# A change to a kernel

A Trainium2 kernel in raw Bass. Each change is traced through the code before it is run; then its result is given, and at the end why.

## The inputs

From the reference program:

~~~python
D_MODEL = 1024
BATCH = 1
SEQ = 512
DEPTH = 2
N_EVEN = (DEPTH + 1) // 2
N_ODD = DEPTH // 2
NORM_EPS = 1e-6
RG_WIDTH = D_MODEL
RG_HEADS = 8
RG_HEAD_DIM = RG_WIDTH // RG_HEADS
RG_CONV = 4
RG_C = 8.0
RG_CONV_LEFT = 2
SC_WIDTH = D_MODEL
SC_CONV = 3
SC_CONV_LEFT = 1
EVEN_IN = 2 * RG_WIDTH + 4 * SC_WIDTH
EVEN_MIX = RG_WIDTH + SC_WIDTH
GLA_HEADS = 4
GLA_KEY = D_MODEL // 2
GLA_VAL = D_MODEL
GLA_DK = GLA_KEY // GLA_HEADS
GLA_DV = GLA_VAL // GLA_HEADS
GLA_RANK = 16
GLA_NORMALIZER = 16.0
GLA_CHUNK = 64
ODD_IN = 2 * GLA_KEY + 2 * GLA_VAL + 2 * GLA_RANK
N_A_LAYERS = DEPTH // 2
N_B_LAYERS = DEPTH - N_A_LAYERS
HEAD_DIM = 64
SB_HEADS = D_MODEL // HEAD_DIM
NSA_HEADS = D_MODEL // HEAD_DIM
NSA_KV_HEADS = 4
NSA_GROUP = NSA_HEADS // NSA_KV_HEADS
N_BRANCHES = 3
ROPE_DIMS = HEAD_DIM // 4
ROPE_THETA = 500000.0
D_FF = -(-8 * D_MODEL // (3 * 256)) * 256
Q_BLOCK = 128
SEL_Q_BLOCK = 64
CMP_BLOCK = 32
CMP_STRIDE = 16
CMP_HIDDEN = 4 * HEAD_DIM
SEL_BLOCK = 64
def setup_inputs(seed=0):
    out = dict(first_inputs(seed))
    for name, value in second_inputs(seed + 1).items():
        if name != "x":
            out[name + "_2"] = value
    return out
def setup_inputs(seed=0):
    import zlib
    import numpy as np
    out = dict(_drawn_inputs(seed))
    spreads = {}
    factors = {'rg_gate_b': 8.0,
     'ffn1_norm_2': 8.0,
     'mix_norm_2': 6.218,
     'ffn2_norm_2': 8.0,
     'kv_norm_2': 8.0,
     'nsa_k_norm_2': 8.0,
     'cmp_pos_k_2': 8.0,
     'cmp_pos_v_2': 36.208,
     'nsa_q_norm_2': 8.0}
    for name, (base, spread) in spreads.items():
        noise = np.random.default_rng([zlib.crc32(name.encode()), seed]).standard_normal(out[name].shape)
        drawn = base * np.exp(spread * noise) if base else spread * noise
        out[name] = __import__('jax').numpy.asarray(drawn.astype(out[name].dtype))
    for name, factor in factors.items():
        out[name] = (out[name] * factor).astype(out[name].dtype)
    return out
~~~

## The kernel

This version passes the check below. Parts that the changes do not touch are left out, as marked.

~~~python
from contextlib import ExitStack
import numpy as np
import concourse.bass as bass
from concourse import mybir
F32 = mybir.dt.float32
BF16 = mybir.dt.bfloat16
F32R = mybir.dt.float32r
U32 = mybir.dt.uint32
ACT = mybir.ActivationFunctionType
ALU = mybir.AluOpType
AX = mybir.AxisListType.X
P = 128
# ... lines 13 to 15 left out
TT = T // P
EPS = 1e-6
RG_HEADS = 8
GLA_HEADS, GLA_DK, GLA_DV, GLA_RANK, GLA_CHUNK = 4, 128, 256, 16, 64
# ... lines 20 to 46 left out
CONSTS = [
# ... lines 48 to 50 left out
    ("pos_k", 16), ("pos_v", 16), ("eps", 1), ("valid", 4), ("ones", 128),
# ... lines 52 to 71 left out
updates_done states_done o_done o_scaled o_turned o_wide mix_first
# ... lines 73 to 81 left out
ODD_BANK = [6, 7, 0, 1, 2, 4, 5, 6]
# ... lines 83 to 86 left out
EVEN_BANK = [0, 1, 2, 4, 5, 6, 7, 0]
def build(nc, x_in, consts_in, gates_in, weights, out):
    ctx = ExitStack()
    with ctx:
        sem = {}
# ... lines 92 to 135 left out
        eps = con("eps")
# ... lines 137 to 168 left out
        def update_of(step, d):
            odd = (step + d) % 2
            return ps[:, step // 2 % 2 * 2 + odd, step % 2 * GLA_DV:(step % 2 + 1) * GLA_DV]
# ... lines 172 to 176 left out
        def square_act(act, s, t, src):
# ... lines 178 to 182 left out
            return nc.scalar.activation(square_bank(s, t), src, ACT.Square).then_inc(sem["square_ready"], 1)
# ... lines 184 to 190 left out
        def high_x_act(act, f, t):
            nc.scalar.activation(hi[:, t, :], res[:, t, :], ACT.Identity, scale=con("g_" + f)[:, t:t + 1])\
# ... lines 193 to 226 left out
        def rinv_act(act, s):
            if not s.endswith("post"):
                act.preload_act_table_set(LOG_SET)
            if s in TOKENS:
                act.wait_ge(sem["token_sums"], TOKENS.index(s) + 1)
                nc.scalar.activation(troot, ps[:, TOKEN_BANK, 0:2 * TT:2], ACT.Ln, bias=eps, scale=1.0 / D)\
                    .then_inc(sem["token_root"], 1)
            if s in ROWS:
                act.wait_ge(sem["sumsq_ready"], ROWS.index(s) + 1)
                nc.scalar.activation(root[:, :], ps[:, SUM_BANK, :], ACT.Ln, bias=eps, scale=1.0 / D)\
                    .then_inc(sem["root_ready"], 1)
            act.drain()
            if s in ROWS:
                nc.scalar.activation(rinv[:, :], root[:, :], ACT.Exp, scale=-0.5).then_inc(sem["rinv_ready"], 1)
            if s in TOKENS:
                nc.scalar.activation(rtok, troot, ACT.Exp, scale=-0.5).then_inc(sem["token_rinv"], 1)
# ... lines 243 to 281 left out
        def product(bank, j, kt, x_hi, x_lo, wait_tile=None, first_k=0, last_k=None):
            for k in range(first_k, kt if last_k is None else last_k):
                if wait_tile is not None:
                    wait_tile(k)
                w = slice(k * P, (k + 1) * P)
                nc.tensor.matmul(bank, w_hi[:, j % 2, w], x_hi[:, k, :], start=(k == 0), stop=False)
                nc.tensor.matmul(bank, w_hi[:, j % 2, w], x_lo[:, k, :], start=False, stop=False)
                mm = nc.tensor.matmul(bank, w_lo[:, j % 2, w], x_hi[:, k, :], start=False, stop=(k == kt - 1))
            if last_k is None:
                mm.then_inc(sem["slots_used"], 1)
        def token_product(pe, name, g, bank, halves=None, between={}):
            for j in range(RING):
                pe.wait_ge(sem["w_ready"], ready(name, RING * g + j + 1))
                for k2 in range(2):
                    k = 2 * j + k2
                    w = slice(k2 * 512, (k2 + 1) * 512)
                    if halves is not None:
                        halves[0](k)
                    for t in range(TT):
                        tok = slice(t * P, (t + 1) * P)
                        o = ps[:, bank + t, :]
# ... lines 303 to 306 left out
                    for t in range(TT):
                        tok = slice(t * P, (t + 1) * P)
                        mm = nc.tensor.matmul(ps[:, bank + t, :], lo[:, k, tok], w_hi[:, j % 2, w], start=False,
# ... lines 310 to 348 left out
        v_o = r.tiles(TT, GLA_HEADS * GLA_DV)
# ... lines 350 to 353 left out
        tb = r.tiles(2)
# ... lines 355 to 361 left out
        ssum, slog, sinv = r.take(TT), r.take(TT), r.take(TT)
        assert r.at <= FREE
        st = [[st_0[:, 0, :], st_0[:, 1, :]], [qk_o[:, 0, :], qk_o[:, 4, :]]]
        on_o = [qk_o[:, (1, 5)[t // 2], t % 2 * GLA_DV:(t % 2 + 1) * GLA_DV] for t in range(TT)]
# ... lines 366 to 372 left out
        states = [[r.take(GLA_DV) for n in range(GLA_NCH - 1)] for d in range(2)]
# ... lines 374 to 395 left out
        SB_BANK = [4, 0, 2]
# ... lines 397 to 448 left out
        zmx, bias, psm, coef = (r.take(16).rearrange("p (b i e) -> p b i e", b=4, i=2) for _ in range(4))
# ... lines 450 to 503 left out
        def _(pe):
# ... lines 505 to 509 left out
            def first_products():
                for o, k in ([(0, k) for k in range(5)] + [(1, 0), (0, 5), (1, 1), (0, 6), (1, 2), (0, 7)]
# ... lines 512 to 514 left out
                    w = slice(k * P, (k + 1) * P)
# ... lines 516 to 558 left out
            for n, (m, k) in enumerate(EVEN_OUT):
# ... lines 560 to 569 left out
                bank = ps[:, EVEN_BANK[m], :]
                w = slice(n % 8 * P, (n % 8 + 1) * P)
                j = n // 8 % 2
                x_hi = hi[:, k, :] if k < DT else lo[:, k - DT, :]
                nc.tensor.matmul(bank, w_hi[:, j, w], x_hi, start=(k == EVEN_K[0]), stop=False)
                nc.tensor.matmul(bank, w_lo[:, j, w], x_hi, start=False, stop=False)
                mm = nc.tensor.matmul(bank, w_hi[:, j, w], y_lo[:, k, :], start=False, stop=(k == EVEN_K[-1]))
# ... lines 577 to 583 left out
            def keep_busy(bank, read):
                pe.wait_ge(sem["y_moved"], read)
                for n in range(20):
                    nc.tensor.matmul(ps[:, bank, 0:3 * P], ident_1, masks[:, 0:3 * P], start=True, stop=True)
# ... lines 588 to 600 left out
            for k in range(DT):
                c = slice(k * 32, (k + 1) * 32)
# ... lines 603 to 606 left out
            w_gate = w_gate_r[:, :].rearrange("p (h d c) -> p h d c", h=GLA_HEADS, d=2)
# ... lines 608 to 618 left out
            def gla_scores(h):
                pe.wait_ge(sem["qk_scaled"], h + 1)
                pe.wait_ge(sem["gate_read"], min(h + 2, GLA_HEADS))
                if h == GLA_HEADS - 1:
                    pe.wait_ge(sem["scores_masked"], h)
                for d in range(2):
                    for t in range(TT):
                        c = slice(t * P, (t + 1) * P)
                        mm = nc.tensor.matmul(ps[:, 6 + d, c], k_in[:, d, c], gq_3[h % 3][:, d, c], start=True, stop=True)
                mm.then_inc(sem["scores_done"], 1)
            def gla_keys(h):
                pe.wait_ge(sem["qk_scaled"], h + 1)
                if h == 0:
                    pe.wait_ge(sem["proj_copied"], 2)
                elif h == 1:
                    pe.wait_ge(sem["kst_copied"], 1)
                else:
                    pe.wait_ge(sem["o_wide"], 2 * (h - 1))
                for d in range(2):
                    for t in range(TT):
                        c = slice(t * P, (t + 1) * P)
                        mm = nc.tensor.transpose(ps[:, 4 + d, c], k_st[:, d, c], ident)
                mm.then_inc(sem["kst_turned"], 1)
            def gla_updates(h, pair):
                if pair >= 2:
                    pe.wait_ge(sem["states_done"], 4 * h + pair - 1)
                else:
                    pe.wait_ge(sem["kst_copied"], h + 1)
                    if h == 0:
                        pe.wait_ge(sem["proj_copied"], (6, 8)[pair])
                        pe.wait_ge(sem["v_copied"], 2 * TT)
                    else:
                        pe.wait_ge(sem["states_done"], 4 * h + pair - 1)
                for step in (2 * pair, 2 * pair + 1)[0:GLA_NCH - 1 - 2 * pair]:
                    for d in range(2):
                        n = step if d == 0 else GLA_NCH - 1 - step
                        low = GLA_CHUNK * (n % 2)
                        rows = slice(low, low + GLA_CHUNK)
                        mm = nc.tensor.matmul(update_of(step, d), kstn[rows, d, n // 2 * P:(n // 2 + 1) * P],
                                              v_o[rows, n // 2, h * GLA_DV:(h + 1) * GLA_DV], start=True, stop=True)
                mm.then_inc(sem["updates_done"], 1)
            def gla_out(h):
                pe.wait_ge(sem["scores_masked"], h + 1)
                pe.wait_ge(sem["kst_copied"], min(h + 2, GLA_HEADS))
                if h == GLA_HEADS - 1:
                    pe.wait_ge(sem["o_wide"], 2 * h)
                pe.wait_ge(sem["states_done"], 4 * h + 4)
                for t in range(TT):
                    c = slice(t * P, (t + 1) * P)
                    cols = slice(t % 2 * GLA_DV, (t % 2 + 1) * GLA_DV)
                    for d in range(2):
                        nc.tensor.matmul(ps[:, 4 + t // 2, cols], st[h % 2][d][:, c], v_o[:, t, h * GLA_DV:(h + 1) * GLA_DV],
                                         start=(d == 0), stop=False, skip_group_check=True)
                    for d in range(2):
                        for half in range(2):
                            n = 2 * t + half
                            if n == (0 if d == 0 else GLA_NCH - 1):
                                continue
# ... lines 677 to 683 stand in the diff
                    for t in range(TT):
                        mm = nc.tensor.transpose(ps[:, 4 + e, t * P:(t + 1) * P], on_o[t][:, e * P:(e + 1) * P], ident)
                mm.then_inc(sem["o_turned"], 1)
            pe.wait_ge(sem["r_moved"], DT)
            token_product(pe, "odd_v2", 0, 0, between={1: lambda: gla_gates(0)})
            for j in range(DT):
                if j == 0:
                    gla_gates(1)
                if j == 2:
                    pe.wait_ge(sem["v_copied"], 2 * TT)
                if j == 4:
                    gla_scores(0)
                    gla_keys(0)
                    pe.wait_ge(sem["proj_copied"], 4)
                if j == 6:
                    gla_gates(2)
                pe.wait_ge(sem["w_ready"], ready("odd_qk", j + 1))
                product(ps[:, (4, 5, 0, 1, 0, 1, 2, 3)[j], :], j, DT, hi, lo)
            gla_scores(1)
            gla_updates(0, 0)
            gla_updates(0, 1)
            gla_updates(0, 2)
            gla_updates(0, 3)
            gla_keys(1)
            def odd_out(n0, n1):
                for n in range(n0, n1):
                    m, k = ODD_OUT[n]
                    if n % 8 == 0:
                        pe.wait_ge(sem["w_ready"], ready("odd_out", n // 8 + 1))
                    if n == 0:
                        pe.wait_ge(sem["scores_masked"], GLA_HEADS)
                    if m in (0, 2):
                        pe.wait_ge(sem["mix_low"], k + 1)
                    if (m, k) == (DT - 1, 0):
                        pe.wait_ge(sem["y_moved"], DT + 1)
                    if n == len(ODD_OUT) - 2:
                        post_sums_pe(pe, "odd_post", False)
                    bank = ps[:, ODD_BANK[m], :]
                    w = slice(n % 8 * P, (n % 8 + 1) * P)
                    j = n // 8 % 2
                    nc.tensor.matmul(bank, out_hi[:, j, w], hi[:, k, :], start=(k == 0), stop=False)
                    nc.tensor.matmul(bank, out_hi[:, j, w], lo[:, k, :], start=False, stop=False)
                    mm = nc.tensor.matmul(bank, out_lo[:, j, w], hi[:, k, :], start=False, stop=(k == DT - 1))
                    if n % 8 == 7:
                        mm.then_inc(sem["slots_used"], 1)
                        if k == DT - 1:
# ... lines 730 to 732 left out
            for h in range(GLA_HEADS):
                if h == GLA_HEADS - 1:
                    odd_out(3, 12)
                gla_out(h)
                if h + 1 < GLA_HEADS:
# ... lines 738 to 741 left out
                if h + 3 < GLA_HEADS:
                    gla_gates(h + 3)
                if h == GLA_HEADS - 2:
                    odd_out(0, 3)
                gla_turn(h)
                if h + 1 < GLA_HEADS:
                    gla_updates(h + 1, 2)
                    gla_updates(h + 1, 3)
                if h + 2 < GLA_HEADS:
# ... lines 751 to 755 left out
            def ffn_pe(which, layer, nth, stats=True, between=None):
                ffn = f"{which}_{layer}"
                tile_ready = x_ready(pe, ffn)
                for half, n in enumerate(HALVES):
# ... lines 760 to 771 left out
                    if half == 0 and ffn == "ffn1_0":
                        high_ready, low_ready = halves_ready(pe, ffn)
                        for j in range(RING):
                            pe.wait_ge(sem["w_ready"], ready(name, j + 1))
                            for k in (2 * j, 2 * j + 1):
                                high_ready(k)
                                for m in range(RING):
                                    w = slice((k % 2 * RING + m) * P, (k % 2 * RING + m + 1) * P)
# ... lines 780 to 782 left out
                                for m in range(RING):
                                    w = slice((k % 2 * RING + m) * P, (k % 2 * RING + m + 1) * P)
# ... lines 785 to 827 left out
            def sb_scores(s):
                p, x = s // 3, s % 3
                bank = SB_BANK[x]
# ... lines 831 to 836 left out
                for i, t in enumerate(SB_TILES[x]):
                    for e in range(2):
                        nc.tensor.matmul(ps[:, bank + e, SB_AT[t]:SB_AT[t] + P], ident_1, sb_neg_1,
                                         start=(i == 0), stop=False, skip_group_check=True)
                for t in SB_TILES[x]:
                    for e in range(2):
                        rows = slice(64 * e, 64 * e + 64)
                        mm = nc.tensor.matmul(ps[:, bank + e, SB_AT[t]:SB_AT[t] + T - t * P],
# ... lines 845 to 847 left out
            def sb_later(s):
                p, x = s // 3, s % 3
                bank = SB_BANK[x]
                for part, made in ((sp_hi, "sp_high"), (sp_lo, "sp_ready")):
                    for e in range(2):
                        pe.wait_ge(sem[made], 2 * s + e + 1)
                        for t in SB_TILES[x]:
                            for t2 in range(t, TT):
                                x2 = (2, 1, 0, 0)[t2]
                                col = SB_AT[t] + (t2 - t) * P
                                mm = nc.tensor.matmul(ps[:, bank + e, col:col + T - t2 * P],
# ... lines 859 to 927 left out
            def cmp_rest(j):
# ... lines 929 to 945 left out
                elif j == 3:
# ... lines 947 to 949 left out
                    for pair in range(2):
                        mm = nc.tensor.transpose(ps[:, 6, pair * N_CMP:(pair + 1) * N_CMP],
                                                 kcn[0:N_CMP, pair * P:(pair + 1) * P], ident[0:N_CMP, 0:N_CMP])
# ... lines 953 to 987 left out
            def nsa_scores(s):
# ... lines 989 to 995 left out
                if kind == NSA_KINDS - 1:
                    for t in range(TT):
                        for e in range(2):
                            rows = slice(64 * e, 64 * e + 64)
# ... lines 1000 to 1004 left out
                else:
                    for i, (br, t, at) in enumerate(NSA_PARTS[kind]):
                        for e in range(2):
                            rows = slice(64 * e, 64 * e + 64)
# ... lines 1009 to 1080 left out
        def _(act):
# ... lines 1082 to 1086 left out
            nc.scalar.activation(lt[:, 1, :], lt[:, 0, :], ACT.Exp, scale=-1.0).then_inc(sem["log_ready"], 1)
            for k in range(DT):
                act.wait_ge(x_landed[k], 16)
                nc.scalar.activation(plain_hi[:, k, :], res[:, k, :], ACT.Identity, scale=con("g_even_pre")[:, k:k + 1])\
# ... lines 1091 to 1094 left out
            nc.scalar.activation(rinv_even, root[:, :], ACT.Exp, scale=-0.5).then_inc(sem["rinv_copied"], 1)
            def even_act(i, jj, c=None):
# ... lines 1097 to 1116 left out
                for d in range(2):
                    nc.scalar.activation(rg[d], ps[:, 4 + 2 * d, :], ACT.Sigmoid, bias=par[:, 2 * d:2 * d + 1])
                    a = nc.scalar.activation(ig[:, d, :], ps[:, 5 + 2 * d, :], ACT.Sigmoid,
                                             bias=par[:, 2 * d + 1:2 * d + 2])
# ... lines 1121 to 1124 left out
                for d in range(2):
                    nc.scalar.activation(ag[:, d, :], rg[d], ACT.Exp, scale=nsp_c[:, jj, d:d + 1])
                for d in range(2):
                    a = nc.scalar.activation(hg[d], rg[d], ACT.Tanh, scale=nsp_c[:, jj, d:d + 1])
# ... lines 1129 to 1132 left out
                for d in range(2):
                    act.wait_ge(sem["factor_ready"], 4 * i + (2 * jj + d + 1))
                    nc.scalar.activation(rg[d], tg[d], ACT.Sqrt, scale=-1.0).then_inc(sem["root_b_ready"], 1)
# ... lines 1136 to 1148 left out
            def move_y(y, s, done, wait):
                for m in range(DT):
                    if m == DT - 1:
                        act.preload_act_table_set(LOG_SET)
                        nc.scalar.activation(root[:, :], wait(m), ACT.Square).then_inc(sem["square_ready"], 1)
                    bank = wait(m)
                    nc.scalar.activation(y[:, m, :], bank, ACT.Copy)
                    if m < DT - 1:
                        square_act(act, s, m, bank)
# ... lines 1158 to 1172 left out
                return ps[:, ODD_BANK[m], :]
            move_y(ytmp, "even_post", 0, even_y)
            square_behind("odd_pre", RES["even_out"])
            rinv_act(act, "odd_pre")
            def move_v(name, g, bank, dst):
                act.wait_ge(sem["slots_used"], used(name, RING * (g + 1)))
                for t in range(TT):
                    nc.scalar.activation(dst[:, t, :], ps[:, bank + t, :], ACT.Identity, scale=rtok[:, t:t + 1])\
                        .then_inc(sem["v_copied"], 1)
            act.wait_ge(sem["token_rinv"], TOKENS.index("odd_pre") + 1)
            move_v("odd_v", 0, 0, v_o[:, :, 0:512])
            for m in range(DT):
                act.wait_ge(sem["proj_scaled"], m + 1)
                nc.scalar.activation(r_o[:, m, :], ps[:, (4 + m) % 8, :], ACT.Silu).then_inc(sem["r_moved"], 1)
            act.preload_act_table_set(LOG_SET)
            act.wait_ge(sem["lr_copied"], 1)
            for rows in (0, 64):
                a = nc.scalar.activation(lr_t[rows:rows + 32, :], lr_f[0:32, :], ACT.Copy)
            a.then_inc(sem["lr_high"], 1)
            gate_bias = con("gla_bias")
            def gla_logs(h):
                act.wait_ge(sem["gate_done"], h + 1)
                if h > 0:
                    act.wait_ge(sem["cum_ready"], h)
                for d in range(2):
                    a = nc.scalar.activation(gq_3[h % 3][:, d, :], ps[:, 6 + d, :], ACT.Identity, bias=gate_bias[:, 2 * h + d:2 * h + d + 1])
                a.then_inc(sem["gate_read"], 1)
                act.drain()
                nc.scalar.activation(tb[:, :, :], gq_3[h % 3][:, :, :], ACT.Abs)
                act.drain()
                nc.scalar.activation(tb[:, :, :], tb[:, :, :], ACT.Exp, scale=-1.0)
                act.drain()
                nc.scalar.activation(tb[:, :, :], tb[:, :, :], ACT.Ln, bias=1.0).then_inc(sem["gate_log"], 1)
            def gla_exps(h):
                act.wait_ge(sem["cum_ready"], h + 1)
                nc.scalar.activation(k_st[:, :, :], k_st[:, :, :], ACT.Exp, scale=1.0 / 16).then_inc(sem["exps_ready"], 1)
                if h > 0:
                    act.wait_ge(sem["scores_done"], h)
                nc.scalar.activation(k_in[:, :, :], tb[:, :, :], ACT.Exp, scale=-1.0 / 16).then_inc(sem["exps_ready"], 1)
                nc.scalar.activation(gq_3[h % 3][:, :, :], tb[:, :, :], ACT.Exp, scale=1.0 / 16).then_inc(sem["exps_ready"], 1)
                act.drain()
            def gla_kst(h):
                act.wait_ge(sem["kst_turned"], h + 1)
                if h == 0:
                    act.wait_ge(sem["slots_used"], used("odd_qk", DT))
                for d in range(2):
# ... lines 1219 to 1238 stand in the diff
                    act.wait_ge(sem["o_wide"], 2 * h + e + 1)
                    nc.scalar.activation(hi[:, 2 * h + e, :], hn[h % 2][e], ACT.Copy).then_inc(sem["mix_high"], 1)
            gla_logs(0)
            move_v("odd_v2", 0, 0, v_o[:, :, 512:1024])
            gla_exps(0)
            gla_logs(1)
            gla_exps(1)
            gla_logs(2)
            gla_kst(0)
            gla_kst(1)
            gla_exps(2)
            for h in range(GLA_HEADS):
                gla_norm(h)
                if h + 3 < GLA_HEADS:
                    gla_logs(h + 3)
                if h + 2 < GLA_HEADS:
                    gla_kst(h + 2)
                if h + 1 < GLA_HEADS:
                    gla_high(h)
                if h + 3 < GLA_HEADS:
                    gla_exps(h + 3)
            gla_high(GLA_HEADS - 1)
            move_y(ytmp_o, "odd_post", DT, odd_y)
            square_behind("ffn1_0", RES["odd_out"])
            def ffn_act(which, layer, nth, stats=True, after=None):
                if stats:
                    rinv_act(act, f"{which}_{layer}")
                for half, n in enumerate(HALVES):
                    before = FT * nth + HALVES[0] * half
                    def hidden(i, banks, order=(0, 1)):
                        for nth, j in enumerate(order):
                            act.wait_ge(sem["gate_scaled"], 2 * i + (before + nth + 1))
                            gate = ps[:, banks[j], :]
                            nc.scalar.activation(gate, gate, ACT.Silu).then_inc(sem["silu_done"], 1)
                            act.wait_ge(sem["hidden_wide"], 2 * i + (before + nth + 1))
                            nc.scalar.activation(hid_hi[:, 2 * i + j, :], wide[:, j, :], ACT.Copy)\
                                .then_inc(sem["hidden_high"], 1)
                    peeled = 2 if (which, layer, half) == ("ffn1", 0, 0) else 0
                    if peeled:
                        hidden(0, (0, 2), (1, 0))
                        hidden(1, (4, 2))
                    with act.Fori(0, n // 2 - peeled) as i:
                        hidden(i + peeled if peeled else i, (0, 2))
                if after:
                    for t in range(DT):
                        finish_act(act, after, t, RES[f"{which}_{layer}"] + DT + t)
# ... lines 1285 to 1290 left out
            def sb_logs(s):
# ... lines 1292 to 1298 left out
                nc.scalar.activation(l, l, ACT.Exp, scale=-1.0)
            def sb_weights(s):
# ... lines 1301 to 1304 left out
                nc.scalar.activation(wb[:, s % 2, :, 0:SB_COLS[x]], ps[:, SB_BANK[x]:SB_BANK[x] + 2, 0:SB_COLS[x]], ACT.Exp)\
                    .then_inc(sem["w_done"], 1)
            for s in range(SB_STEPS + 2):
# ... lines 1308 to 1311 left out
                if s < SB_STEPS:
                    l = lg_of(s)
                    act.drain()
                    nc.scalar.activation(l, l, ACT.Ln, bias=1.0).then_inc(sem["log_done"], 1)
# ... lines 1316 to 1319 left out
            for c in range(2):
                pos = con("pos_k" if c == 0 else "pos_v")
                act.wait_ge(sem["c_moved"], 2 * c + 2)
                for m in range(16):
                    op = nc.scalar.activation(xb[:, c, m, :].rearrange("p (g n) -> p g n", g=KV_HEADS),
                                              x2[:, c, :, 2 * m:2 * m + 16 * (N_CMP - 1) + 1:16], ACT.Identity,
                                              bias=pos[:, m:m + 1])
# ... lines 1327 to 1329 left out
            for t in range(TT):
                if t >= 2:
                    act.wait_ge(sem["k_sums"], t - 1)
                nc.scalar.activation(kk[:, t, :], ps[:, 4 + t, :], ACT.Identity, scale=rtok[:, t:t + 1])
                nc.scalar.activation(ksq[:, t % 2, :], ps[:, 4 + t, :], ACT.Square, scale=rtok[:, t:t + 1])
                act.drain().then_inc(sem["k_squares"], 1)
            act.wait_ge(sem["k_sums"], TT)
            nc.scalar.activation(kroot[:, :, :], kss[:, :, :], ACT.Sqrt, bias=eps, scale=1.0 / HD).then_inc(sem["k_roots"], 1)
# ... lines 1338 to 1354 left out
            nc.scalar.activation(kcsq[0:N_CMP, :], ps[0:N_CMP, 5, 0:256], ACT.Square).then_inc(sem["kc_squares"], 1)
            nc.scalar.activation(v_c[0:N_CMP, :], ps[0:N_CMP, 5, 256:512], ACT.Copy)
            act.wait_ge(sem["kc_sums"], 1)
            nc.scalar.activation(kcroot[0:N_CMP, :], kcs[0:N_CMP, :], ACT.Sqrt, bias=eps[0:N_CMP, :], scale=1.0 / HD)\
                .then_inc(sem["kc_root"], 1)
            ffn_act("ffn1", 1, 2, stats=False, after="mix_1")
            def q_copy(m):
# ... lines 1362 to 1365 left out
                nc.scalar.activation(gq[:, m % 2, :], ps[:, Q_BANK[m], :], ACT.Identity, scale=con("q_norm"))
                nc.scalar.activation(sq_q[:, m % 2, :], ps[:, Q_BANK[m], :], ACT.Square).then_inc(sem["q_copied"], 1)
            def q_root(n):
                act.wait_ge(sem["norms_mm"], 4 * n + 4)
                for t in range(TT):
                    op = nc.scalar.activation(ssq[:, t, 8 * n:8 * n + 8], ps[:, 7, t * 16 + 8 * n:t * 16 + 8 * n + 8], ACT.Ln,
                                              bias=eps, scale=rtok2[:, t:t + 1])
                op.then_inc(sem["norms_read"], 1)
                act.drain()
                nc.scalar.activation(rq[:, :, 8 * n:8 * n + 8], ssq[:, :, 8 * n:8 * n + 8], ACT.Exp, scale=-0.5)\
                    .then_inc(sem["norm_root"], 1)
            for m in range(DT - 1):
# ... lines 1378 to 1383 left out
                if m == 3:
                    act.wait_ge(sem["norm_scale"], 1)
                    act.wait_ge(sem["gates_turned"], 1)
                    for t in range(TT):
                        op = nc.scalar.activation(gts[:, t, :], ps[:, 4, t * 48:(t + 1) * 48], ACT.Sigmoid, scale=rtok[:, t:t + 1])
# ... lines 1389 to 1392 left out
            def nsa_probs(s):
                p, kind, slot = nsa_step(s)
                act.wait_ge(sem["max_ready"], s + 1)
                if kind == NSA_KINDS - 1:
                    nc.scalar.activation(pr_c[:, :, :, :], pr_c[:, :, :, :], ACT.Exp).then_inc(sem["probs_ready"], 1)
# ... lines 1398 to 1400 left out
                for i, (br, t, at) in enumerate(NSA_PARTS[kind]):
                    for e in range(2):
                        cols = slice(at, at + (t + 1) * P)
                        nc.scalar.activation(pr_of(s, e)[:, cols], ps[:, slot + e, cols], ACT.Exp,
                                             bias=bias[:, s % 4, i, e:e + 1], scale=rq[:, t, 2 * p + e:2 * p + e + 1],
                                             accum_out=psm[:, s % 4, i, e:e + 1])
# ... lines 1407 to 1430 left out
        def _(dve):
# ... lines 1432 to 1470 left out
            def even_dve(i, jj, c=None):
                def scale_plain(n):
                    if c == 0:
                        dve.wait_ge(sem["slots_used"], used("even_in", n + 1))
                        bank = ps[:, n % RING, :]
                        V.tensor_tensor(bank, bank, rinv[:, :], ALU.mult).then_inc(sem["plain_scaled"], 1)
# ... lines 1477 to 1545 left out
                for d in range(2):
# ... lines 1547 to 1550 left out
                    way = slice(None, None, 1 if d == 0 else -1)
# ... lines 1552 to 1605 left out
            V.tensor_copy(gate_hi[64:96, :], gate[64:96, :])
            V.tensor_copy(w_gate_r[0:64, :], gate[0:64, :])
            dve.drain()
            V.tensor_tensor(w_gate_r[64:96, :], gate[64:96, :], gate_hi[64:96, :].bitcast(F32), ALU.subtract)
            for m in range(DT):
                dve.wait_ge(sem["slots_used"], used("odd_r", m + 1))
                bank = ps[:, (4 + m) % 8, :]
                V.tensor_tensor(bank, bank, rinv[:, :], ALU.mult).then_inc(sem["proj_scaled"], 1)
            dve.wait_ge(sem["lr_done"], 1)
            V.tensor_tensor(lr_f[0:32, :], ps[0:32, 4, :], rinv[0:32, :], ALU.mult).then_inc(sem["lr_copied"], 1)
            dve.wait_ge(sem["lr_high"], 1)
            V.tensor_tensor(lr_t[32:64, :], lr_f[0:32, :], lr_t[0:32, :].bitcast(F32), ALU.subtract).then_inc(sem["lr_ready"], 1)
            gla_keep = con("gla_keep").rearrange("p (d t) -> p d t", d=2).bitcast(U32)
            chunk_keep = con("chunk_keep").rearrange("p (d t) -> p d t", d=2)
            for d in range(2):
                V.memset(st[0][d], 0.0)
            def gla_sums(h):
                dve.wait_ge(sem["gate_log"], h + 1)
                V.scalar_tensor_tensor(gq_3[h % 3][:, :, :], gq_3[h % 3][:, :, :], 0.0, tb[:, :, :], ALU.min, ALU.subtract)
                dve.drain()
                for d in range(2):
                    way = slice(None, None, 1 if d == 0 else -1)
                    V.tensor_tensor_scan(tb[:, d, way], chunk_keep[:, d, way], gq_3[h % 3][:, d, way], 0.0, ALU.mult, ALU.add)
                dve.drain()
                if h > 0:
                    dve.wait_ge(sem["kst_turned"], h)
                for d in range(2):
                    b3 = tb[:, d, :].rearrange("p (n t) -> p n t", t=GLA_CHUNK)
                    edge = GLA_CHUNK - 1 if d == 0 else 0
                    op = V.tensor_tensor(k_st[:, d, :].rearrange("p (n t) -> p n t", t=GLA_CHUNK),
                                         b3[:, :, edge:edge + 1].to_broadcast([P, GLA_NCH, GLA_CHUNK]), b3, ALU.subtract)
                op.then_inc(sem["cum_ready"], 1)
            def gla_scale(h):
                q, k = (qk_o[:, m:m + 1, :].to_broadcast([P, 2, T]) for m in (h, 4 + h))
                dve.wait_ge(sem["exps_ready"], 3 * h + 1)
                V.tensor_tensor(k_st[:, :, :], k, k_st[:, :, :], ALU.mult)
                dve.wait_ge(sem["exps_ready"], 3 * h + 2)
                V.tensor_tensor(k_in[:, :, :], k, k_in[:, :, :], ALU.mult)
                dve.wait_ge(sem["exps_ready"], 3 * h + 3)
                for d in range(2):
                    edge = GLA_CHUNK - 1 if d == 0 else 0
                    V.tensor_copy(e_d[:, 2 * (h % 2) + d, :],
                                  gq_3[h % 3][:, d, edge:edge + (GLA_NCH - 1) * GLA_CHUNK + 1:GLA_CHUNK])
                dve.drain()
                V.scalar_tensor_tensor(gq_3[h % 3][:, :, :], q, float(GLA_DK) ** -0.5, gq_3[h % 3][:, :, :],
                                       ALU.mult, ALU.mult).then_inc(sem["qk_scaled"], 1)
# ... lines 1652 to 1664 stand in the diff
                        dve.wait_ge(sem["updates_done"], 4 * h + step // 2 + 1)
                    for d in range(2):
                        n = step if d == 0 else GLA_NCH - 1 - step
                        nxt = n + (1 if d == 0 else -1)
                        if step == 0:
                            op = V.tensor_copy(state_of(d, nxt), update_of(step, d))
                        else:
                            op = V.scalar_tensor_tensor(state_of(d, nxt), state_of(d, n), e_d[:, 2 * (h % 2) + d, n:n + 1],
                                                        update_of(step, d), ALU.mult, ALU.add)
                    if step % 2 == 1 or step == GLA_NCH - 2:
                        op.then_inc(sem["states_done"], 1)
            def gla_wide(h):
                dve.drain()
                dve.wait_ge(sem["o_turned"], h + 1)
                for e in range(2):
                    V.scalar_tensor_tensor(hn[h % 2][e], ps[:, 4 + e, :], con("gla_g")[:, e:e + 1], r_o[:, 2 * h + e, :],
                                           ALU.mult, ALU.mult).then_inc(sem["o_wide"], 1)
            def gla_low(h):
                for e in range(2):
                    dve.wait_ge(sem["mix_high"], 2 * h + e + 1)
                    V.tensor_tensor(lo[:, 2 * h + e, :], hn[h % 2][e], hi[:, 2 * h + e, :].bitcast(F32), ALU.subtract)\
                        .then_inc(sem["mix_low"], 1)
            def move_qk(j):
                m = j // 2 + 4 * (j % 2)
                dve.wait_ge(sem["slots_used"], used("odd_qk", j + 1))
                V.tensor_tensor(qk_o[:, m, :], ps[:, (4, 5, 0, 1, 0, 1, 2, 3)[j], :], rinv[:, :], ALU.mult)\
                    .then_inc(sem["proj_copied"], 1)
            early, late = range(0, 4), range(4, GLA_NCH - 1)
            gla_sums(0)
            move_qk(0)
            move_qk(1)
            dve.drain()
            gla_scale(0)
            dve.drain()
            for d in range(2):
                V.memset(st[1][d], 0.0)
            move_qk(2)
            move_qk(3)
            gla_sums(1)
            gla_mask(0)
            move_qk(4)
            move_qk(5)
            gla_scale(1)
            move_qk(6)
            move_qk(7)
            gla_states(0, early)
            gla_states(0, late)
            for h in range(GLA_HEADS):
                if h == 2:
                    gla_low(0)
                if h + 2 < GLA_HEADS:
                    gla_sums(h + 2)
                if h + 1 < GLA_HEADS:
# ... lines 1718 to 1720 left out
                if h + 2 < GLA_HEADS:
                    gla_scale(h + 2)
                if h + 1 < GLA_HEADS:
                    gla_states(h + 1, early)
                gla_wide(h)
                if h + 1 < GLA_HEADS:
                    gla_states(h + 1, late)
            gla_low(GLA_HEADS - 1)
# ... lines 1729 to 1770 left out
            def qk_move(m, bank):
                if m < DT:
                    op = V.scalar_tensor_tensor(qk_s[:, m, :], ps[:, bank, :], HD ** -0.5, rinv[:, :], ALU.mult, ALU.mult)
                else:
                    op = V.tensor_tensor(qk_s[:, m, :], ps[:, bank, :], rinv[:, :], ALU.mult)
# ... lines 1776 to 1828 left out
            for m in range(4):
                c, pair = m // 2, m % 2
                dve.wait_ge(sem["slots_used"], used("kv_c", m + 1))
                for half in range(2):
                    rows = slice(64 * half, 64 * half + 64)
                    V.tensor_tensor(x2[0:64, c, 2 * pair + half, :], ps[rows, m, :], rinv[rows, :], ALU.mult)
                    op = V.tensor_tensor(x2[64:128, c, 2 * pair + half, 0:T - 1], ps[rows, m, 1:T], rinv[rows, 1:T], ALU.mult)
# ... lines 1836 to 1896 left out
            def keys_c():
                dve.wait_ge(sem["kc_turned"], 1)
                for pair in range(2):
                    for half in range(2):
                        for e in range(2):
                            V.tensor_copy(k_c3[64 * e:64 * e + 64, 2 * pair + half, :],
                                          ps[64 * half:64 * half + 64, 6, pair * N_CMP:(pair + 1) * N_CMP])
# ... lines 1904 to 1916 left out
            def q_shift(m, n):
                row = 32 * n
                to = slice(row ^ 32, (row ^ 32) + 8)
                row = slice(row, row + 8)
# ... lines 1921 to 1926 left out
            def q_scales(n):
                some = slice(8 * n, 8 * n + 8)
# ... lines 1929 to 1948 left out
            def nsa_maxima(s):
                p, kind, slot = nsa_step(s)
                both = slice(slot, slot + 2)
# ... lines 1952 to 1968 left out
                heads = slice(2 * p, 2 * p + 2)
                if len(parts) == 1:
                    scale = nr[:, 3, heads]
                    V.tensor_tensor(bias[:, s % 4, 0, :], zmx[:, s % 4, 0, :], scale, ALU.mult).then_inc(sem["max_ready"], 1)
                elif kind == 4:
                    scale = nr[:, 1:2, heads].to_broadcast([P, 2, 2])
                    V.tensor_tensor(bias[:, s % 4, :, :], zmx[:, s % 4, :, :], scale, ALU.mult).then_inc(sem["max_ready"], 1)
                else:
                    scale = nr[:, 0:3:2, heads]
                    V.tensor_tensor(bias[:, s % 4, :, :], zmx[:, s % 4, :, :], scale, ALU.mult).then_inc(sem["max_ready"], 1)
            def nsa_coef(s):
                p, kind, _ = nsa_step(s)
                heads = slice(2 * p, 2 * p + 2)
# ... lines 1982 to 2012 left out
            q_sum(DT - 2)
            nsa_maxima(2)
            for it in range(1, NSA_STEPS + 4):
                compressed = it + 2 < NSA_STEPS and (it + 2) % NSA_KINDS == NSA_KINDS - 1
                if compressed and it - 1 >= 0:
                    nsa_low_half(it - 1)
                if compressed:
                    nsa_coef(it + 1)
                if it + 2 < NSA_STEPS:
                    nsa_maxima(it + 2)
                if 0 <= it + 1 < NSA_STEPS and not compressed:
                    nsa_coef(it + 1)
                if 0 <= it - 1 < NSA_STEPS and not compressed:
                    nsa_low_half(it - 1)
                if 0 <= it - 4 and (it - 4) % NSA_KINDS == NSA_KINDS - 1:
                    nsa_mix_low((it - 4) // NSA_KINDS)
                if it == 1:
                    dve.wait_ge(sem["q_copied"], DT)
                if it <= 4:
                    q_shift(DT - 1, it - 1)
                if it == 5:
                    q_sum(DT - 1)
                if it == 6:
                    q_scales(1)
                    dve.drain()
            add_dve("nsa_out", "ffn2_1")
            ffn_dve("ffn2", 1, 3)
        @block.gpsimd
        def _(pool):
            G = nc.gpsimd
            pool.sem_inc(sem["w_ready"], RING)
            cols = cols_of["even_in"]
            pool.wait_ge(landed[0], 16)
            pool.wait_ge(sem["slots_used"], 1)
            G.tensor_copy(w_hi[:, 0, 0:cols], ring[:, 0, 0:cols]).then_inc(sem["w_cast"], 1)
            pool.wait_ge(sem["w_ready"], ready("even_in", 1))
            for j in range(1, RING):
                split_slot(pool, "even_in", 0, j)
            with pool.Fori(0, slots_of["even_in"] // RING - 1) as i:
                for j in range(RING):
                    split_slot(pool, "even_in", i + 1, j)
            pool.wait_ge(sem["consts_landed"], 16)
            for dst, name in ((ident_1, "ident"), (causal_1, "causal_neg"), (sb_neg_1, "sb_neg"), (neg_c_1, "neg_c")):
                G.tensor_copy(dst, con(name))
            split_pool(pool, "even_out")
            split_first(pool, "odd_v")
            split_pool(pool, "odd_r", "odd_v2", "odd_qk")
            pool.wait_ge(sem["kst_turned"], GLA_HEADS)
            pool.wait_ge(sem["scores_done"], GLA_HEADS)
            split_slot(pool, "odd_out", 0, 0)
            pool.wait_ge(sem["o_done"], GLA_HEADS - 1)
            for j in range(1, 2 * RING):
                split_slot(pool, "odd_out", j // RING, j % RING)
            split_first(pool, "ffn1_in_0_0")
            split_pool(pool, *(name for name, _, _ in ffn_stream("ffn1", 0)[1:]), "sb_qk", "sb_v", "sb_late",
                       "sb_out", *(name for name, _, _ in ffn_stream("ffn2", 0)), "kv_c", "kv_kv", "cmp_w1",
                       *(name for name, _, _ in ffn_stream("ffn1", 1)))
            split_slot(pool, "nsa_q", 0, 0)
            split_slot(pool, "nsa_q", 0, 1)
            def q_cosine(m):
                pool.wait_ge(sem["q_copied"], m + 1)
                if m >= 2:
                    pool.wait_ge(sem["q_rotated"], m - 1)
                G.tensor_tensor(q_t1[:, m % 2, :], gq[:, m % 2, :], con("cos"), ALU.mult).then_inc(sem["q_cosines"], 1)
            for m in range(DT - 1):
                if m + 2 < DT:
                    split_slot(pool, "nsa_q", (m + 2) // RING, (m + 2) % RING)
                q_cosine(m)
            split_slot(pool, "nsa_out", 0, 0)
            def nsa_scale(s):
                p, kind, _ = nsa_step(s)
                pool.wait_ge(sem["coef_ready"], s + 1)
                if kind == NSA_KINDS - 1:
                    G.tensor_tensor(pr_c[:, :, :, :], pr_c[:, :, :, :], coef_c.rearrange("p e (t o) -> p e t o", o=1)
                                    .to_broadcast([P, 2, TT, N_CMP]), ALU.mult).then_inc(sem["scaled"], 1)
                    return
                for i, (br, t, at) in enumerate(NSA_PARTS[kind]):
                    for e in range(2):
                        part = pr_of(s, e)[:, at:at + (t + 1) * P]
                        op = G.tensor_scalar(part, part, coef[:, s % 4, i, e:e + 1], None, ALU.mult)
                op.then_inc(sem["scaled"], 1)
            nsa_scale(0)
            nsa_scale(1)
            q_cosine(DT - 1)
            for s in range(2, NSA_STEPS):
                nsa_scale(s)
            for n in range(1, DT):
                split_slot(pool, "nsa_out", n // RING, n % RING)
            split_pool(pool, *(name for name, _, _ in ffn_stream("ffn2", 1)))
def by_tiles(w):
    k, m = w.shape
    return w.reshape(k // P, P, m // P, P).transpose(2, 1, 0, 3).reshape(m // P, P, k)
def by_columns(w):
    k, m = w.shape
    return w.reshape(4, 2, P, m // 512, 512).transpose(3, 0, 2, 1, 4).reshape(m // 128, P, 1024)
def col(v):
    return v.reshape(-1, P).T
KEY_ORDER = np.concatenate([np.arange(0, 8), np.arange(16, 40), np.arange(8, 16), np.arange(40, 64)])
def key_order(w):
    return w.reshape(w.shape[0], -1, HD)[:, :, KEY_ORDER].reshape(w.shape)
def tables():
# ... lines 2114 to 2150 left out
    t["eps"] = np.full((P, 1), EPS, f)
    return t
def kernel(**inputs):
# ... lines 2154 to 2164 left out
    c["gla_bias"] = a["gla_b_gate"][0].reshape(2, GLA_HEADS, P).transpose(2, 1, 0).reshape(P, 8)
# ... lines 2166 to 2172 left out
    gate_lr = np.zeros((P, GLA_HEADS, 2, P), np.float32)
    for d in range(2):
        gate_lr[d * GLA_RANK:(d + 1) * GLA_RANK, :, d, :] = a["gla_w_gate_lr"][0, d].reshape(GLA_RANK, GLA_HEADS, P)
# ... lines 2176 to 2195 left out
    w["odd_qk"] = by_tiles(w_odd[:, 0:1024])[[m for h in range(GLA_HEADS) for m in (h, GLA_HEADS + h)]]
# ... lines 2197 to 2201 left out
    for which in ("ffn1", "ffn2"):
        for layer in range(2):
            both = by_tiles(a[f"{which}_w_in_2"][layer]).reshape(2, FT, P, D).transpose(1, 0, 2, 3)
            down = a[f"{which}_w_out_2"][layer]
            for half, n in enumerate(HALVES):
                tiles = slice(HALVES[0] * half, HALVES[0] * half + n)
# ... lines 2208 to 2235 left out
~~~

## The check

Each version is built for the chip and then run in the instruction-level simulator with its race detector on. The run must end, and the outputs must be finite and agree with the reference within bounds. A version can fail by a data race, a semaphore race, a deadlock, NaN or inf, wrong values, a read of memory that it has not written, or a refusal by the build. The simulator fills memory that was never written with NaN and refuses most reads of bytes that still belong to an earlier tile.

## Change 1, to the kernel above

~~~diff
--- before.py
+++ after.py
@@ -677,7 +677,8 @@
                             mm = nc.tensor.matmul(ps[GLA_CHUNK * half:GLA_CHUNK * (half + 1), 4 + t // 2, cols],
                                                   gq_3[h % 3][:, d, n * GLA_CHUNK:(n + 1) * GLA_CHUNK],
                                                   state_of(d, n), start=False, stop=True, skip_group_check=True)
-                mm.then_inc(sem["o_done"], 1)
+                    if t % 2 == 1:
+                        mm.then_inc(sem["o_done"], 1)
             def gla_turn(h):
                 pe.wait_ge(sem["o_scaled"], h + 1)
                 for e in range(2):
@@ -1219,20 +1220,22 @@
                     a = nc.scalar.activation(kstn[:, d, :], ps[:, 4 + d, :], ACT.Copy)
                 a.then_inc(sem["kst_copied"], 1)
             def gla_norm(h):
-                act.wait_ge(sem["o_done"], h + 1)
                 o = [ps[:, 4 + t // 2, t % 2 * GLA_DV:(t % 2 + 1) * GLA_DV] for t in range(TT)]
-                for t in range(TT):
-                    nc.scalar.activation(tb[:, t // 2, t % 2 * GLA_DV:(t % 2 + 1) * GLA_DV], o[t], ACT.Square,
-                                         accum_out=ssum[:, t:t + 1])
-                act.drain()
-                nc.scalar.activation(slog, ssum, ACT.Ln, bias=eps, scale=1.0 / GLA_DV)
-                act.drain()
-                nc.scalar.activation(sinv, slog, ACT.Exp, scale=-0.5)
-                act.drain()
-                if h > 0:
-                    act.wait_ge(sem["o_turned"], h)
-                for t in range(TT):
-                    a = nc.scalar.activation(on_o[t], o[t], ACT.Identity, scale=sinv[:, t:t + 1])
+                for bank in range(2):
+                    pair = slice(2 * bank, 2 * bank + 2)
+                    act.wait_ge(sem["o_done"], 2 * h + bank + 1)
+                    for t in (2 * bank, 2 * bank + 1):
+                        nc.scalar.activation(tb[:, t // 2, t % 2 * GLA_DV:(t % 2 + 1) * GLA_DV], o[t], ACT.Square,
+                                             accum_out=ssum[:, t:t + 1])
+                    act.drain()
+                    nc.scalar.activation(slog[:, pair], ssum[:, pair], ACT.Ln, bias=eps, scale=1.0 / GLA_DV)
+                    act.drain()
+                    nc.scalar.activation(sinv[:, pair], slog[:, pair], ACT.Exp, scale=-0.5)
+                    act.drain()
+                    if h > 0 and bank == 0:
+                        act.wait_ge(sem["o_turned"], h)
+                    for t in (2 * bank, 2 * bank + 1):
+                        a = nc.scalar.activation(on_o[t], o[t], ACT.Identity, scale=sinv[:, t:t + 1])
                 a.then_inc(sem["o_scaled"], 1)
             def gla_high(h):
                 for e in range(2):
@@ -1652,13 +1655,13 @@
             def gla_mask(h):
                 dve.wait_ge(sem["scores_done"], h + 1)
                 if h >= 2:
-                    dve.wait_ge(sem["o_done"], h - 1)
+                    dve.wait_ge(sem["o_done"], 2 * (h - 1))
                 for d in range(2):
                     op = V.copy_predicated(st[h % 2][d], gla_keep[:, d, :], ps[:, 6 + d, :])
                 op.then_inc(sem["scores_masked"], 1)
             def gla_states(h, steps):
                 if h > 0 and steps[0] == 0:
-                    dve.wait_ge(sem["o_done"], h)
+                    dve.wait_ge(sem["o_done"], 2 * h)
                 for step in steps:
                     dve.drain()
                     if step % 2 == 0:
~~~

### Trace

1. The hunks, in order.
 - `gla_out` (PE): `mm.then_inc(sem["o_done"], 1)` moves into the `t` loop under `t % 2 == 1`. Each head now raises `o_done` by 2, after t=1 (bank 4) and t=3 (bank 5).
 - `gla_norm` (ACT): it is split into two passes by bank, each with its own `o_done` wait. It touches `tb`, `ssum`, `slog`, `sinv`, `on_o`.
 - `gla_mask` (DVE): the wait becomes `2 * (h - 1)`.
 - `gla_states` (DVE): the wait becomes `2 * h`.

2. Which matmul carries each increment? At t=1, n is 2 or 3, nothing is skipped, and the last `mm` is d=1, half=1. At t=3, the pair d=1, n=7 equals `GLA_NCH - 1` and is skipped, so the last `mm` is d=1, half=0, n=6. Both are the last matmul issued into their bank. The Trainium skill's TensorE page says matmuls start and complete in program order, so the increment covers the whole bank. After head h the value is 2h+2: 2, 4, 6, 8.

3. `gla_norm` waits `2 * h + bank + 1`. Head 0 waits for 1 and 2, head 1 for 3 and 4, head 3 for 7 and 8. Does pass 0 read a bank that PE is still writing? With `bank`=0, t is 0 and 1, so `o[t]` lies in bank 4, while PE is then writing `4 + t // 2` = 5. The skill's PSUM page has different banks running without collision. Pass 1 reads bank 5 after t=3. The value cannot reach 2h+1 early, because head h-1 leaves it at 2h. These waits are exact.

4. Small operands of `gla_norm`. `ssum[:, t:t+1]` for the pair is written by the two squares, a drain follows, then `slog[:, pair]`, a drain, `sinv[:, pair]`, a drain, then the `scale=` reads. Each pass reads only the two columns it wrote. `pair` is `slice(0, 2)` then `slice(2, 4)`, and all shapes are [P, 2]. `con("eps")` stays the bias. Pass 1 writes columns 2 and 3, which pass 0 does not use.

5. `on_o` writes. `on_o[0..1]` is `qk_o[:, 1]` and `on_o[2..3]` is `qk_o[:, 5]`. For h>0, `o_turned >= h` is waited for in pass 0 and ACT issues pass 1 later, so both passes are covered. For h=0, could the earlier pass overwrite q and k of head 1 before `gla_scale(1)` reads them? `gla_out(0)` first waits `states_done >= 4`. DVE issues `gla_states(0, ...)` after `gla_scale(1)`, and `states_done` comes after drains, so the reads are over before t=0 is issued.

6. `tb` is overwritten by the squares. Before `gla_norm(0)` ACT has run `gla_exps(2)`, which waited `cum_ready >= 3`, so DVE's last use of `tb` for head 2 is behind it. After `gla_norm(0)` the next `gla_logs` comes on ACT itself, and `gla_exps(3)`, which waits `cum_ready >= 4`, comes before the later norms. `a.then_inc(sem["o_scaled"], 1)` still fires once per head, on t=3's Identity. The skill gives ScalarE a strict FIFO queue, so t=0 to 2 are behind it.

7. The DVE waits. `gla_mask(2)` waited 1 and now waits 2; `gla_mask(3)` waited 2 and now waits 4. These are heads 0 and 1 complete, as before. `gla_states(1..3)` waits 2, 4, 6, which is heads 0, 1 and 2 complete. No deadlock arises: each value is raised by a `gla_out` that the old code already waited for.

8. Are there other readers of `o_done`? In the gpsimd block stands `pool.wait_ge(sem["o_done"], GLA_HEADS - 1)`, which the diff does not touch. It waits for 3. Before, 3 meant that `gla_out(0)`, `gla_out(1)` and `gla_out(2)` were done. Now 3 is reached at t=1 of `gla_out(1)`, and all of `gla_out(2)` is no longer covered.

9. What does that wait release? The loop `for j in range(1, 2 * RING): split_slot(pool, "odd_out", ...)`. Slot 0 is split before it, after `kst_turned >= 4` and `scores_done >= 4`. `odd_out` reads `out_hi[:, n // 8 % 2, w]` and `out_lo`, 1024 columns of each half, so slot 1 goes to half 1. Slot 0's waits name exactly the last readers of `k_st` (the transposes) and `k_in` (the scores). Slot 1's extra wait names the last reader of something `gla_out` of heads 0 to 2 uses. Head 3 uses `gq_3[0]`, and `gq_3[1]` and `gq_3[2]` (two tiles of 2 by 512 columns) are last read by heads 1 and 2, so they fit half 1 of `out_hi` and `out_lo`. The allocation lines are left out, so this overlay is an inference.

10. Could the two earlier pool waits still hold the pool until `gla_out(2)` has finished? `gla_out(2)` waits `kst_copied >= min(4, 4)` = 4, and `gla_kst(3)` waits `kst_turned >= 4`, so `gla_keys(3)` finishes before `gla_out(2)` begins. That wait gives no protection. `gla_scores(0)` and `gla_scores(1)` come before the loop, and an `if h + 2 < GLA_HEADS` block ends each trip, with its body left out. By that pattern `gla_scores(3)` sits in trip h=1, after `gla_out(1)` and before `gla_out(2)`. If it stood in trip 2 after `gla_out(2)`, the old `o_done` wait would have been redundant.

11. So on the pool, after `scores_done` = 4, `o_done` is already 4 and the wait for 3 passes at once. Slot 1's cast may write its half while `gla_out(2)` waits for `kst_copied` and `states_done >= 12` or reads `gq_3[2][:, d, ...]`. Could `split_slot` close this? Its body is left out; its ring waits concern the DMA landing and earlier `odd_out` slots, and half 1's first use has no earlier `odd_out` reader. PE's own `w_ready` waits order the reads of slot 1 after the write, not the write after `gla_out(2)`.

12. Weighing. The retimed ACT and DVE code should hold. The stale pool wait should let the weight split write bytes that `gla_out(2)` still reads, with nothing ordering the two. The race detector should report that before any wrong value is compared. The remaining doubt is the unseen allocation and the place of `gla_scores(3)`. The forecast is a data race between GpSimd's writes and TensorE's reads.

Verdict before the run: it fails with a data race (chance of passing: 7 in 100).

### Result

The version read memory that it had not written, or went out of bounds.

~~~text
RuntimeError: Attempt to read data for sbuf tensor arena_62 (id: 19) accessed memory that's potentially conflicting with
  - out_lo_72 (line 104, 
~~~

## Trying a fix

Step 8 found the fault: the pool's wait for `o_done` at `GLA_HEADS - 1`, that is 3, is now met inside `gla_out(1)`. The message, cut after "line 104,", names `arena_62` being read where `out_lo_72` conflicts, which likely is step 9's overlay of slot 1 on head 2's tiles. The wait needs 6, three whole heads.

~~~diff
--- before.py
+++ after.py
@@ -2064,5 +2064,5 @@
             pool.wait_ge(sem["scores_done"], GLA_HEADS)
             split_slot(pool, "odd_out", 0, 0)
-            pool.wait_ge(sem["o_done"], GLA_HEADS - 1)
+            pool.wait_ge(sem["o_done"], 2 * (GLA_HEADS - 1))
             for j in range(1, 2 * RING):
                 split_slot(pool, "odd_out", j // RING, j % RING)
~~~

With two increments per head, the value 6 is reached only at t=3 of `gla_out(2)`, so the pool again starts slot 1 where it started before the change. No new cycle arises, because the same matmul released it then. The other printed `o_done` waits are already doubled. What remains is a reader of the count in a left-out line, or a hazard in the two-pass `gla_norm` that this message hid; both look unlikely. Chance of passing: 90 in 100.

The patched version passed the check.

The pass confirms that the pool's wait was the fault. It does not show which tiles lie under `out_lo`: the tie to head 2's tiles guesses at left-out lines, as the try's "likely" says. The patch cures the fault and gives up nothing of the change, since 6 is raised by the same matmul that raised 3 before. No other printed `o_done` wait needs mending. The patched version was not run on a chip.

## Why change 1 failed

A wait for at least a count stands for an event only while the number of increments per event stays the same, so doubling the increments halves what an unchanged threshold covers. That follows from the printed counts. Before the change the third increment came at the end of `gla_out(2)` and kept the weight split behind head 2's reads.

A chip could be harmed too (not run): the Trainium skill's architecture page calls unsynchronised access by two engines to one memory a real hazard, and the late read can take weight bytes.

The trace in hindsight. Steps 8 to 11 reached the cause, with the overlay and the place of `gla_scores(3)` inferred from left-out lines. The false step is 12: "The race detector should report that before any wrong value is compared." It took for granted that an overlap between two unordered engines surfaces as a race. Step 9 had already inferred that the `gq_3` tiles share bytes with `out_hi` and `out_lo`, and the printed check says the simulator "refuses most reads of bytes that still belong to an earlier tile". That rule pointed to the kind of failure that was reported, a refused read.

Step 11 had also placed the cast ahead of the remaining reads, which makes the late read the event to classify. The recounts in steps 2, 3 and 7 hold, and the patched version passed with them unchanged.

To carry over. When a change alters how many times a semaphore is raised per trip, recount every wait on that name on every engine, including queues the diff leaves alone. If the early wait releases a write to a differently named tensor over the same bytes, expect that this simulator may refuse the later read rather than report a race.
